# A change to a kernel

A Trainium2 kernel in Tile. Each change is traced through the code before it is run; then its result is given, and at the end why.

## The inputs

From the reference program:

~~~python
D_MODEL = 2048
BATCH = 1
SEQ = 256
DEPTH = 2
D_MIX = D_MODEL
DIFF_WIDTH = D_MIX // 2
DIFF_HEAD_DIM = 128
DIFF_V_DIM = 2 * DIFF_HEAD_DIM
DIFF_HEADS = DIFF_WIDTH // DIFF_V_DIM
MLA_V = 128
MLA_HEADS = (D_MIX - DIFF_WIDTH) // MLA_V
MLA_NOPE = 128
MLA_ROPE = 64
Q_LORA = D_MODEL // 4
KV_LORA = D_MODEL // 8
D_FF = 4 * D_MODEL
NUM_BUCKETS = 32
MAX_DISTANCE = 128
ROPE_THETA = 10000.0
Q_BLOCK = 128
EPS = 1e-6
DIFF_Q_COLS = DIFF_HEADS * 2 * DIFF_HEAD_DIM
DIFF_K_COLS = DIFF_HEADS * 2 * DIFF_HEAD_DIM
DIFF_V_COLS = DIFF_HEADS * DIFF_V_DIM
OFF_DQ = 0
OFF_DK = OFF_DQ + DIFF_Q_COLS
OFF_DV = OFF_DK + DIFF_K_COLS
OFF_CQ = OFF_DV + DIFF_V_COLS
OFF_CKV = OFF_CQ + Q_LORA
OFF_KR = OFF_CKV + KV_LORA
IN_COLS = OFF_KR + MLA_ROPE
kernel_name = "hybrid_diffattn_mla_encoder"
_drawn_inputs = setup_inputs
def setup_inputs(seed: int = 0) -> dict:
    key = jax.random.key(seed)
    ks = jax.random.split(key, 24)
    f32 = jnp.float32
    def nrm(k, shape, scale):
        return jax.random.normal(k, shape, f32) * scale
    x = jax.random.normal(ks[0], (BATCH, SEQ, D_MODEL), f32)
    c = jax.random.normal(ks[1], (BATCH, D_MODEL), f32)
    offset = jax.random.randint(ks[2], (BATCH,), 0, 1024, dtype=jnp.int32)
    positions = (offset[:, None] + jnp.arange(SEQ, dtype=jnp.int32)[None, :]).astype(jnp.int32)
    return {
        "x": x,
        "c": c,
        "positions": positions,
        "rel_bias_table": nrm(ks[3], (NUM_BUCKETS, DIFF_HEADS), 0.5),
        "w_ada": nrm(ks[4], (DEPTH, D_MODEL, 6 * D_MODEL), D_MODEL ** -0.5),
        "b_ada": nrm(ks[5], (DEPTH, 6 * D_MODEL), 0.02),
        "w_in": nrm(ks[6], (DEPTH, D_MODEL, IN_COLS), D_MODEL ** -0.5),
        "diff_lambda_q1": nrm(ks[7], (DEPTH, DIFF_HEAD_DIM), 0.1),
        "diff_lambda_k1": nrm(ks[8], (DEPTH, DIFF_HEAD_DIM), 0.1),
        "diff_lambda_q2": nrm(ks[9], (DEPTH, DIFF_HEAD_DIM), 0.1),
        "diff_lambda_k2": nrm(ks[10], (DEPTH, DIFF_HEAD_DIM), 0.1),
        "diff_subln_g": 1.0 + nrm(ks[11], (DEPTH, DIFF_V_DIM), 0.02),
        "q_norm_g": 1.0 + nrm(ks[12], (DEPTH, Q_LORA), 0.02),
        "w_uq": nrm(ks[13], (DEPTH, Q_LORA, MLA_HEADS * (MLA_NOPE + MLA_ROPE)), Q_LORA ** -0.5),
        "kv_norm_g": 1.0 + nrm(ks[14], (DEPTH, KV_LORA), 0.02),
        "w_ukv": nrm(ks[15], (DEPTH, KV_LORA, MLA_HEADS * (MLA_NOPE + MLA_V)), KV_LORA ** -0.5),
        "w_o": nrm(ks[16], (DEPTH, D_MIX, D_MODEL), D_MIX ** -0.5),
        "w_mlp_in": nrm(ks[17], (DEPTH, D_MODEL, D_FF), D_MODEL ** -0.5),
        "w_mlp_out": nrm(ks[18], (DEPTH, D_FF, D_MODEL), D_FF ** -0.5),
        "final_norm_g": 1.0 + nrm(ks[19], (D_MODEL,), 0.02),
    }
def setup_inputs(seed=0):
    import zlib
    import numpy as np
    out = dict(_drawn_inputs(seed))
    spreads = {}
    factors = {'diff_lambda_k1': 8.0,
     'diff_lambda_q2': 4.538,
     'diff_subln_g': 7.15,
     'q_norm_g': 8.0,
     'kv_norm_g': 8.0,
     'final_norm_g': 2.942}
    for name, (base, spread) in spreads.items():
        noise = np.random.default_rng([zlib.crc32(name.encode()), seed]).standard_normal(out[name].shape)
        drawn = base * np.exp(spread * noise) if base else spread * noise
        out[name] = __import__('jax').numpy.asarray(drawn.astype(out[name].dtype))
    for name, factor in factors.items():
        out[name] = (out[name] * factor).astype(out[name].dtype)
    return out
~~~

## The kernel

This version passes the check below. Parts that the changes do not touch are left out, as marked.

~~~python
import math
from contextlib import ExitStack
import numpy as np
import concourse.bass as bass
from concourse import mybir
from concourse.masks import make_identity
F32 = mybir.dt.float32
F32R = mybir.dt.float32r
I32 = mybir.dt.int32
AF = mybir.ActivationFunctionType
ALU = mybir.AluOpType
AX = mybir.AxisListType
P = 128
T = 256
D = 2048
NK = D // P
# ... lines 17 to 19 left out
DFF = 8192
NFB = DFF // D
EPS = 1e-6
INV_D = 1.0 / D
# ... lines 24 to 49 left out
def two_pi_parts():
    parts, rest = [], 2.0 * math.pi
    for _ in range(6):
        e = math.floor(math.log2(rest))
        q = 2.0 ** (e - 5)
        part = math.floor(rest / q) * q
        parts.append(part)
        rest -= part
    parts.append(rest)
    return parts
def consts():
    c = np.zeros((P, NCONST), np.float32)
    p = np.arange(P)
    c[p, C_DELTA + p % 32] = 1.0
    c[p, C_PERM + (p ^ 32)] = 1.0
    for g in range(8):
        for r in range(4):
            b = 4 * g + r
            n = b % 16
            lo, hi = BUCKET_FROM[n], BUCKET_FROM[n + 1] - 1
            sign = -1.0 if b < 16 else 1.0
            rows = slice(32 * r, 32 * r + 32)
            if b == 16:
                c[rows, C_CB + g], c[rows, C_W2 + g] = 0.0, -1.0
            else:
                c[rows, C_CB + g] = -sign * (lo + hi) / 2.0
                c[rows, C_W2 + g] = ((hi - lo) / 2.0 + 0.25) ** 2
    c[:, C_ONE : C_ONE + 2] = 1.0
    c[:32, C_ONE + 1] = 0.0
    c[:, C_FREQ] = np.asarray(INV_FREQ, np.float32)[p % 32]
    c[:, C_SGN] = np.where(p % 64 < 32, -1.0, 1.0)
# ... lines 81 to 88 stand in the diff
        self.nc, self.tc, self.io = tc.nc, tc, io
        pool = lambda name, bufs, **k: ctx.enter_context(tc.tile_pool(name=name, bufs=bufs, **k))
        self.cp = pool("cp", 1)
        self.wp = pool("wp", 4)
        self.up = pool("up", 40)
        self.tp = pool("tp", 6)
        self.sp = pool("sp", 8)
        self.pp = pool("pp", 8, space=bass.MemoryType.PSUM)
        self.dp = pool("dp", 1, space=bass.MemoryType.DRAM)
        self.ada_todo, self.ada_here, self.rate, self.credit = [], [], 0.0, 0.0
        self.sums, self.by_act, self.by_dve = [], [], []
        self.bias_out = None
        self.quiet = False
        self.n = 0
    def name(self, s):
        self.n += 1
        return f"{s}_{self.n}"
    def u(self, name, dt=F32):
        return self.up.tile([P, 2, T], dt, tag="u", name=self.name(name))
    def t(self, name, dt=F32):
        return self.tp.tile([P, 2, T], dt, tag="t", name=self.name(name))
    def s(self, name, n=2):
        return self.sp.tile([P, n], F32, tag=f"s{n}", name=self.name(name), bufs=8 if n < P else 1)
    def bank(self, name):
        return self.pp.tile([P, 2, T], F32, tag="b", name=self.name(name))
    def weights(self, src, width=2048, order=None):
        raw = self.raw(src, width)
        half = width // 2
        out = []
        for i in range(2):
            w, ins = self.part(raw, i, half, order and order[1], order and order[0])
            out.append(w)
        self.more_ada(ins)
        return out
    def part(self, raw, i, half, after=None, hi_after=None):
        v = raw[:, i * half : (i + 1) * half]
        hi = self.wp.tile([P, half], F32R, tag="hi", name=self.name("hi"), bufs=4)
        lo = self.wp.tile([P, half], F32R, tag="lo", name=self.name("lo"), bufs=4)
        ins = self.nc.scalar.activation(hi, v, AF.Copy)
        if hi_after is not None:
            self.behind(ins, hi_after)
        ins = self.nc.vector.tensor_tensor(lo, v, hi.bitcast(F32), ALU.subtract)
        if after is not None:
            self.behind(ins, after)
        return (hi, lo), ins
    def more_ada(self, after):
# ... lines 135 to 137 left out
        self.credit += self.rate
# ... lines 139 to 145 left out
    def parts(self, name):
        v = self.u(name, F32R)
        return v[:, 0], v[:, 1], v.rearrange("p a b -> p (a b)")
    def split(self, val, name, wide=False):
# ... lines 150 to 154 left out
        out = [self.parts(name) for _ in range(2)]
        for i, (hi, lo, _) in enumerate(out):
# ... lines 157 to 159 left out
    def mac(self, ps, w, c, m, x, first, last, shared=False, after=None):
        mm = self.nc.tensor.matmul
        hi, lo = w[0][:, c : c + m], w[1][:, c : c + m]
        ins = mm(ps, hi, x[0], start=first, stop=False, skip_group_check=shared)
        if after is not None:
            self.behind(ins, after)
        mm(ps, hi, x[1], start=False, stop=False, skip_group_check=shared)
        self.last_mac = mm(ps, lo, x[0], start=False, stop=last, skip_group_check=shared)
    def tile_cols(self, ps, src, xs, m=P):
        nk = len(xs)
        w = self.weights(src, nk * m)
        per = nk // 2
        for k in range(nk):
            self.mac(ps, w[k // per], (k % per) * m, m, xs[k], k == 0, k == nk - 1)
    def wides(self, srcs, xs):
        mm = self.nc.tensor.matmul
        nk = len(xs)
        per = nk // 2
        tiles = [(self.bank("ps"), self.weights(src, nk * P)) for src in srcs]
        part = lambda w, k, j: w[k // per][j][:, (k % per) * P : (k % per) * P + P]
        for ps, w in tiles:
            for k, x in enumerate(xs):
                mm(ps.rearrange("p a b -> p (a b)"), part(w, k, 0), x[2], start=k == 0, stop=False)
        for ps, w in tiles:
            for k, x in enumerate(xs):
                mm(ps[:, 0], part(w, k, 1), x[0], start=False, stop=k == nk - 1)
        return [ps for ps, _ in tiles]
    def pair(self, srcs, xs):
        ps = self.bank("ps")
        for j, src in enumerate(srcs):
            self.tile_cols(ps[:, j], src, xs)
# ... lines 191 to 193 left out
    def by_k_weights(self, srcs, n, whole, order=None):
        out = []
        for src in srcs:
# ... lines 197 to 201 left out
            else:
                w = self.weights(src, 2 * half, order)
            out.append((w, half))
        return out
    def by_k(self, banks, blocks, xs, k0, nk, n=4, whole=None, apart=False):
        for b, (w, half) in enumerate(blocks):
            for i in range(len(w) * half // (n * P)):
                k = k0 + i
                for j in range(n):
                    tile = n * b + j
                    ps, last = banks[tile // 2][:, tile % 2], k == nk - 1 and tile % 2 == 1
                    c = (i * n + j) * P
                    first = k == 0 and tile % 2 == 0
                    if whole:
                        v = w[c // half][:, c % half : c % half + P]
                        self.nc.tensor.matmul(ps, v, whole[k], start=first, stop=last, skip_group_check=True)
                    else:
                        other = self.last_mac if apart and b and i == 0 else None
                        self.mac(ps, w[c // half], c % half, P, xs[k], first, last, True, other)
    def wide_by_k(self, banks, blocks, xs, k0, nk):
        mm = self.nc.tensor.matmul
        n = len(banks)
        (w, half), = blocks
        groups = [range(n)] if k0 else [range(n // 2), range(n // 2, n)]
        last = None
        for g in groups:
            for i in range(2 * half // (n * P)):
                k = k0 + i
                x, _, both = xs[k]
                part = lambda j, h: w[(i * n + j) * P // half][h][:, (i * n + j) * P % half :][:, :P]
                for h in (1, 0) if k == 0 else (0, 1):
                    for j in g:
                        ps = banks[j]
# ... lines 235 to 239 left out
                        if last is not None:
                            self.behind(ins, last)
            last = ins
    def tokens_by_k(self, pss, w, xs, first, last):
        mm = self.nc.tensor.matmul
        for k, (x, (hi, lo)) in enumerate(zip(xs, w)):
            for t in range(2):
                xh, xl = (v[:, t * P : (t + 1) * P] for v in x[:2])
                ps = pss[t].rearrange("p a b -> p (a b)")
                mm(ps, xh, hi, start=first and k == 0, stop=False)
                mm(ps, xh, lo, start=False, stop=False)
                mm(ps, xl, hi, start=False, stop=last and k == len(xs) - 1)
    def rows_by_k(self, pss, w, xs, kq, ts=(0, 1)):
        mm = self.nc.tensor.matmul
        part = lambda i, h: w[i // 2][h][:, i % 2 * 512 : i % 2 * 512 + 512]
        for h in range(2):
            for i in range(4):
                for t in ts:
                    ps = pss[t].rearrange("p a b -> p (a b)")
                    c = slice(t * P, (t + 1) * P)
                    xh, xl, _ = xs[4 * kq + i]
                    if h == 0:
                        mm(ps, xh[:, c], part(i, 0), start=kq == 0 and i == 0, stop=False)
                        mm(ps, xl[:, c], part(i, 0), start=False, stop=False)
                    else:
                        self.last_mm = mm(ps, xh[:, c], part(i, 1), start=False, stop=kq == 3 and i == 3)
    def rows(self, src, xs, c, last=False):
        pss = [self.bank("pr") for _ in range(2)]
        for kq in range(2 if last else 4):
            if last and kq == 1:
                self.first_squares()
            self.rows_by_k(pss, self.weights(src[c, kq]), xs, kq)
        if last:
            self.quiet = True
            w = [self.weights(src[c, kq]) for kq in (2, 3)]
            for t in range(2):
                for kq in (2, 3):
                    self.rows_by_k(pss, w[kq - 2], xs, kq, (t,))
        return pss
    def small(self, src, xs, n):
        w = self.weights(src)
        nk = len(xs)
        per = nk // 2
        for j in range(n):
            if j % 2 == 0:
                ps = self.bank("pss")
            for k in range(nk):
                self.mac(ps[:, j % 2], w[k // per], (k % per) * n * P + j * P, P, xs[k], k == 0, k == nk - 1)
            if j % 2:
                yield ps
    def copy(self, ps, name, scale=1.0):
        t = self.u(name)
        self.nc.scalar.activation(t, ps, AF.Copy, scale=scale)
        return t
    def ada_plan(self):
        self.mod, self.macc = {}, {}
        for l in range(DEPTH):
            for g in range(6):
                self.mod[l, g] = self.cp.tile([P, NK], F32, name=f"mod{l}{g}")
                self.macc[l, g] = self.cp.tile([P, NK], F32, name=f"macc{l}{g}")
# ... lines 300 to 303 left out
    def ada_load(self):
        w = self.wp.tile([P, D], F32, tag="raw", name=self.name("ada"), bufs=5)
        l, g, i = self.ada_todo.pop(0)
        self.nc.sync.dma_start(w, self.io["w_ada"][l, NK * g + i])
# ... lines 308 to 314 left out
    def ada_sums(self, after=None):
        nc = self.nc
        for w, l, g, i in self.ada_here:
# ... lines 318 to 321 left out
            if after is not None:
                self.behind(ins, after)
            self.sums.append(ins)
            n = 1 if (l, i) in ((0, 0), (0, 1)) and g < 2 else 2
            if i % 2 or n == 1:
                c = slice(i + 1 - n, i + 1)
                v = V_BADA + 96 * l + NK * g + i + 1
# ... lines 329 to 345 left out
    def setup(self):
        nc, io, cp = self.nc, self.io, self.cp
        self.ada_plan()
        self.cond = cp.tile([P, D], F32, name="cond")
        ck = cp.tile([P, NK], F32, name="ck")
# ... lines 351 to 357 left out
        for h in range(2):
            for t in range(2):
                xt[t][h] = self.wp.tile([P, D // 2], F32, tag=("hi", "lo")[h], name=self.name("xt"), bufs=4)
                q = nc.scalar if (h, t) == (1, 0) else nc.sync
                ins = q.dma_start(xt[t][h], io["x"][t, :, D // 2 * h : D // 2 * h + D // 2])
                if q is nc.scalar:
# ... lines 364 to 383 left out
        self.x = cp.tile([P, NK, T], F32, name="x")
        self.xr = self.x.rearrange("p (a b) c -> p a (b c)", a=2)
        tot = self.sp.tile([P, 2, 2], F32, tag="s22", name="xsq")
        for h in range(2):
            for t in range(2):
                junk = self.bias[:, 2 * t : 2 * t + 2].rearrange("p a b c -> p (a b c)")
                ins = nc.scalar.activation(junk, xt[t][h], AF.Square, accum_out=tot[:, h, t : t + 1])
                self.behind(ins, cond_act)
        def turn(n, after=None, later=False):
# ... lines 393 to 399 left out
            def copy(after):
                ins = nc.scalar.activation(self.x[:, k : k + 2], ps, AF.Copy)
                if after is not None:
                    self.behind(ins, after)
            return copy if later else copy(after)
        return tot, turn
# ... lines 406 to 415 left out
        ps = self.bank("pl")[:, 0, :4]
# ... lines 417 to 460 left out
    def bias_rel(self, a, after=None):
# ... lines 462 to 464 left out
        for t in range(2):
# ... lines 466 to 468 left out
            if after is not None:
# ... lines 470 to 492 left out
    def bias_part(self, a):
        nc = self.nc
        lh, ll = self.bt[2:]
        ps = self.bank("pb")
        out = ps.rearrange("p a b -> p (a b)")
        for i, (g, oh) in enumerate(self.marks):
# ... lines 499 to 532 left out
    def sumsq(self, acc, val, alone=False):
# ... lines 534 to 540 left out
        if acc is None:
# ... lines 542 to 548 left out
    def rstd(self, acc, n, warm=False, after=None):
        nc = self.nc
        bank = self.bank("pn")
        ps, r = bank[:, 0, :2], self.s("rms")
        acc = acc[:2] + acc[3:]
        for i, a in enumerate(acc):
# ... lines 555 to 563 left out
        if after is not None:
# ... lines 565 to 568 left out
    def spread(self, out, r, tot, n):
        nc = self.nc
        self.last_sqrt = nc.scalar.activation(r, tot, AF.Sqrt, bias=self.eps, scale=1.0 / n)
# ... lines 572 to 578 left out
    def warm(self, ps, a, n, after=None):
        for _ in range(n):
            ins = self.nc.tensor.matmul(ps, self.ident, a[:, :P], start=True, stop=True)
            if after is not None:
# ... lines 583 to 589 left out
    def scaled(self, f, k, sh, sc, whole, between=None):
        nc = self.nc
        out = [self.parts("h") for _ in range(2)]
        for i, (hi, lo, _) in enumerate(out):
# ... lines 594 to 599 left out
        for i, (hi, lo, _) in enumerate(out):
            ins = nc.scalar.activation(hi, f[:, i], AF.Copy)
        if whole is not None:
            whole += [f[:, 0], f[:, 1]]
        def lows(after=None):
            for i, (hi, lo, _) in enumerate(out):
                low = nc.vector.tensor_tensor(lo, f[:, i], hi.bitcast(F32), ALU.subtract)
                if after is not None:
                    self.behind(low, after)
        return out, lows, ins
    def modulated(self, x, r, k, sh, sc, after=None, act=None):
        nc = self.nc
        t = self.t("ht")
        out = [self.parts("h") for _ in range(2)]
        for i, (hi, lo, _) in enumerate(out):
            c = slice(k + i, k + i + 1)
            ins = nc.vector.scalar_tensor_tensor(t[:, i], x[:, i], sc[:, c], r, ALU.mult, ALU.mult)
            if after is not None:
                self.behind(ins, after[0])
            self.last_h = nc.scalar.activation(hi, t[:, i], AF.Identity, bias=sh[:, c])
            if after is not None:
                self.behind(self.last_h, after[1])
            if act is not None:
# ... lines 623 to 630 left out
    def latent(self, vals, g, acc=None):
# ... lines 632 to 634 left out
        for b, v in enumerate(vals):
# ... lines 636 to 641 left out
    def norm_then_by_k(self, l, sh, sc, src):
        nc = self.nc
        end = self.last_mm
        raws = [self.raw(src[0, b], 1536) for b in range(2 - l)]
        parts = [self.part(raws[0], i, 768)[0] for i in range(2)]
        r, rb = self.s("rms"), self.bank("pn")[:, 0]
        x = [self.turned(0, end)]
# ... lines 649 to 661 left out
        h, gate, banks = [], None, None
        for p in range(8):
# ... lines 664 to 669 left out
            if p == 0:
                x += [self.turn_out(ps, False, self.last_h) for ps in late]
                banks = self.open_banks(6)
                gate = ins, self.last_turn
                for i in range(2, 2 * len(raws)):
                    w, ins = self.part(raws[i // 2], i % 2, 768, ins)
                    parts.append(w)
                blocks = [(parts[2 * b : 2 * b + 2], 768) for b in range(len(raws))]
            else:
                order = (self.last_h, ins) if p == 1 else None
                blocks = self.by_k_weights([src[p, b] for b in range(2 - l)], 6, False, order)
            if l == 0:
                self.by_k(banks, blocks, h, k, NK, 6, apart=p == 0)
            else:
                self.wide_by_k(banks, blocks, h, k, NK)
        return h, banks
    def first_norm_then_by_k(self, acc, src, n, fill, early):
# ... lines 687 to 697 left out
        self.behind(self.sums[0], self.last_rel)
        turned = [turn(i, later=True) for i in range(2)]
        ps, r, s = self.bank("pn")[:, 1], self.tp.tile([P, T], F32, tag="t", name=self.name("rstd")), self.s("rms")
        sum_x = nc.vector.tensor_tensor(s, acc[:, 0], acc[:, 1], ALU.add)
        low = self.last_low()
        root = self.spread(ps, s, s, D)
        for copy in turned:
            copy(self.last_sqrt)
        self.behind(sum_x, self.sums[0])
        self.behind(low, sum_x)
        self.behind(root, low)
        self.behind(self.sums[1], root)
# ... lines 710 to 712 left out
        banks = self.open_banks(2 * n)
        h, whole, made = [], [], []
        sh, sc = self.mod[0, 0], self.mod[0, 1]
        def ready(p):
# ... lines 717 to 721 left out
            self.behind(self.sums[-1], self.last_norm)
# ... lines 723 to 726 left out
        def first():
# ... lines 728 to 737 left out
        lows, blocks = first()
        for p in range(8):
            if p:
                blocks = self.by_k_weights([src[p, b] for b in range(2)], 2 * n, p < WHOLE)
# ... lines 742 to 749 left out
            if p < 7:
                lows = ready(p + 1)
                for ins in self.by_dve:
                    self.behind(ins, self.sums[-2])
                    self.behind(self.sums[-1], ins)
            if p == 0:
                for i in range(2):
                    self.by_k(banks, [([w[i]], 6 * P) for w, _ in blocks], h, i, NK, 2 * n, whole)
            else:
                self.by_k(banks, blocks, h, 2 * p, NK, 2 * n, whole if p < WHOLE else None)
# ... lines 760 to 770 left out
        return h, banks
    def layer(self, l, acc=None):
        nc, io = self.nc, self.io
# ... lines 774 to 777 left out
        def next_by_k(kqs):
            def f(h, whole=()):
                if not later:
                    later.extend(self.open_banks(2))
                for kq in kqs:
                    f32 = whole if 4 * kq + 4 <= len(whole) else None
                    blocks = self.by_k_weights([io["w_d"][l, kq]], 4, f32)
                    self.by_k(later, blocks, h, 4 * kq, NK, 4, f32)
            return f
        if l == 0:
            early = {p: next_by_k(kqs) for p, kqs in EARLY.items()}
            h, banks = self.first_norm_then_by_k(acc, io["w_a"], 3, fill, early)
        else:
            self.rate = RATE_K1
            h, banks = self.norm_then_by_k(l, 0, 1, io["w_a1"])
            nc.gpsimd.dma_start(self.row, self.bias_kept)
        done = sum(len(k) for k in EARLY.values()) if l == 0 else 0
        self.rate = RATE_A0 if l == 0 else RATE_A1
        if l == 0:
            cqr = [self.copy(ps, "cqr") for ps in banks[:2]]
            ckr = self.copy(banks[2], "ckr")
        else:
            cqr = [self.joined(banks[i : i + 2], self.u("cqr")) for i in (0, 2)]
            ckr = self.joined(banks[4:], self.u("ckr"))
# ... lines 802 to 809 left out
        def col(i, out, scale):
            def f():
                if l:
                    if i % 2 == 0:
                        ps = self.wides([io["w_t"][l, i + j] for j in range(2)], h)
                        out.append(self.joined(ps, self.u("k"), scale))
# ... lines 816 to 832 left out
        def up_v():
            w = self.weights(io["w_uv"][l])
            for cg in range(2):
                pss = [self.bank("pv") for _ in range(2)]
                self.tokens_by_k(pss, [[z[:, 512 * cg : 512 * cg + 512] for z in y] for y in w], ckv, True, True)
                vm.append([self.copy(ps, "vm") for ps in pss])
        def val(cg, kq):
            def f():
                if kq == 0:
                    self.pv = [self.bank("pv") for _ in range(2)]
                w = self.weights(io["w_dv"][l, cg, kq])
                w = [[z[:, 512 * j : 512 * j + 512] for z in y] for y in w for j in range(2)]
                self.tokens_by_k(self.pv, w, h[4 * kq : 4 * kq + 4], kq == 0, kq == 3)
                if kq == 3:
# ... lines 847 to 859 left out
        if l == 0:
            next_by_k(range(done, 4))(h)
            q += [self.copy(ps, "q", qs) for ps in banks[3:]]
        else:
            for i in range(0, 6, 2):
                q.append(self.joined(self.wides([io["w_q1"][i + j] for j in range(2)], h), self.u("q"), qs))
            later = self.open_banks(4)
            for kq in range(4):
                self.wide_by_k(later, self.by_k_weights([io["w_d"][l, kq]], 4, None), h, 4 * kq, NK)
# ... lines 869 to 872 left out
        else:
            kk.append(self.joined(later[:2], self.u("k"), -1.0))
            q.append(self.joined(later[2:], self.u("q"), qs))
        acc = None
        if l:
            self.rate = RATE_C1
# ... lines 879 to 881 left out
        for n, (i, dst, scale) in enumerate(order):
# ... lines 883 to 887 left out
        if l:
            self.rate = RATE_A2
        vals = [val(cg, kq) for cg in range(2) for kq in range(4)]
# ... lines 891 to 907 left out
        turn(2)()
        for f in mla[1:3]:
            f()
        up_q(1)
        turn(3)()
        for f in mla[3:6]:
            f()
        self.rate = RATE_V1 if l else RATE_V
        self.interleave(
            vals,
            mla[6:] + [av[0][0], av[1][0]],
        )
        self.rate = RATE_O1 if l else RATE_A0
        self.gate(l, 2)
        pss = [self.bank("pr") for _ in range(2)]
        self.rows_by_k(pss, self.weights(io["w_o"][l, 0, 0]), self.mo, 0)
        for f in (av[0][1], av[1][1], av[2][0], av[3][0]):
            f()
        self.rows_by_k(pss, self.weights(io["w_o"][l, 0, 1]), self.mo, 1)
        av[2][1]()
        av[3][1]()
        o = self.mo + o
        for kq in (2, 3):
            self.rows_by_k(pss, self.weights(io["w_o"][l, 0, kq]), o, kq)
        self.updates(pss, 0, True)
        for c in range(1, 4):
            self.updates(self.rows(io["w_o"][l], o, c, c == 3), c, True)
        self.quiet = False
        self.rate = RATE_K1 if l else RATE_K
        h, banks = self.norm_then_by_k(l, 3, 4, io["w_m0"] if l == 0 else io["w_m01"])
# ... lines 938 to 944 stand in the diff
        self.quiet = False
# ... lines 946 to 952 stand in the diff
                ps = self.wides([io["w_m10"][NK * fb + m + j - 12] for j in range(2)], h)
                for b in banks:
                    hid += self.relu2(b)
                banks = []
                hid += self.relu2(self.joined(ps, self.t("sum")))
# ... lines 958 to 1021 stand in the diff
                    wh, wl = (v[:, 512 * (c ^ i) : 512 * (c ^ i) + 512] for v in w[i])
                    for t in range(2):
                        xh, xl = (v[:, t * P : (t + 1) * P] for v in xs[k][:2])
                        mm(pss[c][t], xh, wh, start=k == 0, stop=False)
                        mm(pss[c][t], xl, wh, start=False, stop=False)
                        mm(pss[c][t], xh, wl, start=False, stop=k == last)
        for c in range(2):
            for t in range(2):
                y = flat(halves[c][t])
                self.nc.vector.tensor_tensor(y, pss[c][t], y, ALU.add)
    def seven(self, src, parts, r, sums, first, last):
        nc = self.nc
        add = nc.vector.tensor_tensor
        flat = lambda v: v.rearrange("p a b -> p (a b)")
        s = flat(self.t("comb"))
        (a11, a12), (a21, a22) = [[r[:, k, P * t : P * t + P] for k in range(2)] for t in range(2)]
        q = [s[:, P * i : P * i + P] for i in range(4)]
        add(q[2], a11, a21, ALU.subtract)
        add(q[0], a21, a22, ALU.add)
        add(q[1], q[0], a11, ALU.subtract)
        add(q[3], a12, q[1], ALU.subtract)
        hi, lo = flat(self.u("sh", F32R)), flat(self.u("sl", F32R))
        nc.scalar.activation(hi, s, AF.Copy)
        add(lo, s, hi.bitcast(F32), ALU.subtract)
        s1, s2, s3, s4 = [[v[:, P * i : P * i + P] for v in (hi, lo)] for i in range(4)]
        (h11, h12), (_, h22) = [[[v[:, P * t : P * t + P] for v in z[:2]] for z in parts] for t in range(2)]
        st = {}
        def product(x, w, i, p):
            ps = flat(sums[p - 1])
            wh, wl = (v[:, 512 * i : 512 * i + 512] for v in w)
            nc.tensor.matmul(ps, x[0], wh, start=first, stop=False)
            nc.tensor.matmul(ps, x[0], wl, start=False, stop=False)
            nc.tensor.matmul(ps, x[1], wh, start=False, stop=last)
        def five():
            if first:
                sums.extend(self.bank("pp") for _ in range(7))
            raw = self.raw(src, 2048)
            comb = self.wp.tile([P, 2048], F32, tag="raw", name=self.name("comb"), bufs=5)
            add(comb[:, :1024], raw[:, 512:1536], raw[:, :1024], ALU.subtract)
            add(comb[:, 1024:1536], raw[:, 1024:1536], comb[:, :512], ALU.subtract)
            add(comb[:, 1536:], comb[:, 1024:1536], raw[:, 1536:], ALU.subtract)
            w = self.part(raw, 0, 512)[0]
            product(h11, w, 0, 1)
            w = self.part(raw, 1, 1024)[0]
            product(h12, w, 1, 2)
            product(s4, w, 0, 3)
            w = self.part(comb, 0, 1024)[0]
            product(s1, w, 0, 5)
            product(s3, w, 1, 7)
            st["comb"] = comb
        def two():
            w = self.part(st["comb"], 1, 1024)[0]
            product(s2, w, 0, 6)
            product(h22, w, 1, 4)
        return [five, two]
    def four(self, sums):
        add = self.nc.vector.tensor_tensor
        p1, p2, p3, p4, p5, p6, p7 = sums
        c11, c12, c21, c22 = [self.t("y") for _ in range(4)]
        def first():
# ... lines 1082 to 1092 left out
        return first, [two, left, right], ([c11, c21], [c12, c22])
# ... lines 1094 to 1096 left out
    def final(self, pss, c):
        nc, fg = self.nc, self.cond
        if c == 0:
            nc.sync.dma_start(fg, self.io["fg"].broadcast_to([P, D]))
# ... lines 1101 to 1103 left out
        for t in range(2):
            self.update(pss[t].rearrange("p a b -> p (a b)"), t, c)
# ... lines 1106 to 1112 left out
        for t in range(2):
            r = self.rr[:, t : t + 1]
            parts = [self.xs_of(t, i) for i in range(4)]
            outs = [self.io["out"][t, :, 512 * i : 512 * i + 512] for i in range(4)]
            ins = nc.vector.tensor_scalar(parts[2], parts[2], r, None, ALU.mult)
            self.behind(ins, ready[1] if t else self.last_x)
            nc.sync.dma_start(outs[2], parts[2])
            other = nc.vector.scalar_tensor_tensor(parts[3], parts[3], r, fg[:, cols], ALU.mult, ALU.mult)
# ... lines 1121 to 1123 left out
            nc.sync.dma_start(outs[3], parts[3])
            for i in range(2):
                nc.scalar.activation(parts[i], parts[i], AF.Copy, scale=r)
                (nc.scalar if t else nc.sync).dma_start(outs[i], parts[i])
    def interleave(self, heavy, light):
        n, done = len(heavy), 0
        for i, f in enumerate(heavy):
            f()
            upto = (i + 1) * len(light) // n
            for g in light[done:upto]:
                g()
            done = upto
    def gate(self, l, g):
        self.ada_need(l, g, NK - 1)
        d = self.dp.tile([NK, P], F32, name=f"gate{l}{g}")
        ps, m = self.bank("pg")[:NK, 0, :P], self.s("modT", P)
        self.nc.tensor.transpose(ps, self.mod[l, g], self.ident)
        self.nc.scalar.activation(m[:NK], ps, AF.Copy)
        self.nc.gpsimd.dma_start(d, m[:NK])
        flat = d.rearrange("k p -> (k p)").unsqueeze(0)
        self.nc.gpsimd.dma_start(self.row, flat.broadcast_to([P, D]))
    def xs_of(self, t, c):
        return self.xr[:, t, 512 * c : 512 * c + 512]
    def update(self, y, t, c):
        nc = self.nc
        tmp = self.t("yg").rearrange("p a b -> p (a b)")
        nc.vector.tensor_tensor(tmp, y, self.row[:, 512 * c : 512 * c + 512], ALU.mult)
        x = self.xs_of(t, c)
        self.last_x = nc.vector.tensor_tensor(x, x, tmp, ALU.add)
    def updates(self, pss, c, last=False):
        for t in range(2):
            self.update(pss[t].rearrange("p a b -> p (a b)"), t, c)
            if last:
                self.squares(t, c)
    def squares(self, t, c):
        if (t, c) == (0, 0):
            self.tot, self.base = self.s("xsq", 8), self.s("base", 2)
        junk = self.t("sq").rearrange("p a b -> p (a b)")
        self.last_square = self.nc.scalar.activation(
            junk, self.xs_of(t, c), AF.Square, accum_out=self.tot[:, 4 * t + c : 4 * t + c + 1]
        )
    def first_squares(self):
        nc, b = self.nc, self.base
        v = self.tot.rearrange("p (t c) -> p t c", t=2)
        nc.vector.tensor_tensor(b, v[:, :, 0], v[:, :, 1], ALU.add)
        nc.vector.tensor_tensor(b, b, v[:, :, 2], ALU.add)
        nc.vector.tensor_scalar(b, b, INV_D, EPS, ALU.mult, ALU.add)
    def roots(self, r, t):
        root = self.nc.scalar.activation(
            r[:, t : t + 1], self.tot[:, 4 * t + 3 : 4 * t + 4], AF.Sqrt, bias=self.base[:, t : t + 1], scale=INV_D
        )
        return root, self.nc.vector.reciprocal(r[:, t : t + 1], r[:, t : t + 1])
    def spread_one(self, out, r, t, after):
        self.last_spread = self.nc.tensor.matmul(
            out[:, t * P : (t + 1) * P], r[:, t : t + 1].broadcast_to([P, P]), self.ident,
            start=True, stop=True, skip_group_check=True,
        )
        self.behind(self.last_spread, after)
    def turn_in(self, p, after):
        ps = self.bank("tx")
        for i in range(2):
            k = 2 * p + i
            for t in range(2):
                ins = self.nc.tensor.transpose(
                    ps[:, i, t * P : (t + 1) * P], self.xr[:, t, k * P : (k + 1) * P], self.ident
                )
                self.behind(ins, after)
        self.last_turned = ins
        return ps
    def turn_out(self, ps, by_dve, behind):
        x = self.u("xT")
        if by_dve:
            ins = self.nc.vector.tensor_copy(x, ps)
        else:
            ins = self.nc.scalar.activation(x, ps, AF.Copy)
        if behind is not None:
            self.behind(ins, behind)
        self.last_turn = ins
        return x
    def turned(self, p, after, by_dve=False, behind=None):
        return self.turn_out(self.turn_in(p, after), by_dve, behind)
    def joined(self, ps, out, scale=1.0):
        for i in range(2):
            self.join(ps[i], out[:, i], scale)
        return out
    def join(self, ps, t, scale=1.0):
        self.nc.scalar.activation(t, ps[:, 0], AF.Copy, scale=scale)
        self.nc.vector.scalar_tensor_tensor(t, ps[:, 1], scale, t, ALU.mult, ALU.add)
    def relu2(self, ps):
        return self.split(self.relu(ps), "hid", True)
# ... lines 1214 to 1233 left out
        ps = self.bank("pqr")
# ... lines 1235 to 1276 left out
    def softmax_parts(self, s, least):
        nc = self.nc
        tot, r = self.s("tot"), self.s("r")
        for t in range(2):
            nc.scalar.activation(
                s[:, t], s[:, t], AF.Exp, bias=least[:, t : t + 1], scale=-1.0, accum_out=tot[:, t : t + 1]
            )
        nc.vector.reciprocal(r, tot)
# ... lines 1285 to 1312 left out
    def diff_steps(self, l, hd, at, v, out):
        nc = self.nc
        st = {}
        def values():
            po = self.bank("po")
            junk, tot, r = self.t("osq"), self.s("otot"), self.s("or")
# ... lines 1319 to 1325 left out
            for t in range(2):
                nc.scalar.activation(junk[:, t], po[:, t], AF.Square, accum_out=tot[:, t : t + 1])
            nc.scalar.activation(r, tot, AF.Sqrt, bias=self.eps, scale=1.0 / 256.0)
# ... lines 1329 to 1333 left out
        def turn():
            o = st["o"]
            pt = self.bank("pot")
            both = [self.parts("do") for _ in range(2)]
# ... lines 1338 to 1340 left out
            for d, (hi, lo, _) in enumerate(both):
# ... lines 1342 to 1346 left out
    def mla_steps(self, l, hm, qn, qr, kn, vm):
        nc = self.nc
        st = {}
        def scores():
            ps = self.bank("psm")
            s, mx = self.t("sm"), self.s("mxm")
            for t in range(2):
                c = slice(t * P, (t + 1) * P)
                rope = qr[hm // 4][hm % 2][:, (hm // 2) % 2, c]
                if l:
                    steps = [(rope, self.kr[:, 0]), (rope, self.kr[:, 1])]
                else:
                    steps = [(rope, self.kr[:, hm % 2])]
                steps.insert(len(steps) * t, (qn[hm // 2][:, hm % 2, c], kn[hm // 2][:, hm % 2]))
                for i, (w, x) in enumerate(steps):
                    nc.tensor.matmul(ps[:, t], w, x, start=i == 0, stop=i == len(steps) - 1)
# ... lines 1363 to 1385 left out
def _ktiles(w):
    k, n = w.shape
    return np.ascontiguousarray(w.reshape(k // P, P, n // P, P).transpose(2, 1, 0, 3)).reshape(n // P, P, k)
def _kquarters(w, c=512, per=4):
    k = w.shape[0] // P
    return np.ascontiguousarray(w.reshape(k // per, per, P, c).transpose(0, 2, 1, 3)).reshape(k // per, P, per * c)
def _kcols(w):
    return np.stack([_kquarters(np.ascontiguousarray(w[:, 512 * c : 512 * c + 512])) for c in range(w.shape[1] // 512)])
def _kblocks(w):
    b = w.reshape(-1, 2, P, 2, 512)
    return np.ascontiguousarray(np.concatenate([b[:, 0, :, 0], b[:, 0, :, 1], b[:, 1, :, 1], b[:, 1, :, 0]], 2))
def _layout(i):
    f = {k: np.asarray(v) for k, v in i.items()}
    a = {}
    a["x"] = np.ascontiguousarray(f["x"][0].reshape(2, P, D))
    a["ck"] = np.ascontiguousarray(f["c"].reshape(NK, P).T)
    pos = f["positions"][0]
    order = [j + 4 * t for j in range(4) for t in range(2)]
    posq = np.tile(pos.reshape(8, 32).T, (4, 1))[:, order]
    a["pos"] = np.ascontiguousarray(np.concatenate([np.broadcast_to(pos, (P, T)), posq], 1))
# ... lines 1406 to 1411 left out
    vec += [np.stack([f[f"diff_lambda_{a}{j}"][l] for a in "qk" for l in range(2) for j in (1, 2)], 1)]
    vec += [np.repeat(f["rel_bias_table"].reshape(8, 4, HD).transpose(1, 0, 2).reshape(4, 32), 32, 0)]
    a["vec"] = np.ascontiguousarray(np.concatenate(vec, 1))
    assert a["vec"].shape == (P, NVEC)
    a["fg"] = f["final_norm_g"].reshape(1, D)
    a["w_ada"] = np.ascontiguousarray(f["w_ada"].transpose(0, 2, 1)).reshape(2, 96, P, D)
    keep = {k: [] for k in ("w_d", "w_t", "w_kr", "w_dv", "w_uq", "w_uk", "w_uv", "w_o", "w_m2")}
    for l in range(2):
        w = f["w_in"][l]
        first = np.concatenate([w[:, 3072:3840], w[:, :768]], 1)
        if l == 0:
            a["w_a"] = np.stack([_kquarters(np.ascontiguousarray(first[:, 768 * j : 768 * j + 768]), 768, 2) for j in range(2)], 1)
        else:
            a["w_a1"] = _kquarters(np.ascontiguousarray(first[:, :768]), 768, 2)[:, None]
            a["w_q1"] = _ktiles(np.ascontiguousarray(first[:, 768:]))
        keep["w_t"].append(_ktiles(np.ascontiguousarray(w[:, 1280:2048])))
        keep["w_d"].append(_kquarters(np.concatenate([w[:, 1024:1280], w[:, 768:1024]], 1)))
        keep["w_kr"].append(_ktiles(np.concatenate([w[:, 3840:3904], w[:, 3872:3904], w[:, 3840:3872]], 1))[0])
        keep["w_dv"].append(np.stack([_kquarters(w[:, 2048 + 512 * g : 2560 + 512 * g]) for g in range(2)]))
        w = f["w_uq"][l].reshape(512, HM, 192)
        nope, rope = w[:, :, :128].reshape(512, 1024), w[:, :, 128:].reshape(512, 512)
        keep["w_uq"].append(np.concatenate([_kquarters(np.ascontiguousarray(z)) for z in (nope[:, :512], nope[:, 512:], rope)]))
        w = f["w_ukv"][l].reshape(256, HM, 256)
        keep["w_uk"].append(_kquarters(np.ascontiguousarray(w[:, :, :128]).reshape(256, 1024), 1024, 2)[0])
        keep["w_uv"].append(_kquarters(np.ascontiguousarray(w[:, :, 128:]).reshape(256, 1024), 1024, 2)[0])
        w = np.concatenate([f["w_o"][l][1024:], f["w_o"][l][:1024]])
        keep["w_o"].append(_kcols(w))
        w = f["w_mlp_in"][l]
        if l == 0:
            a["w_m0"] = np.stack([_kquarters(np.ascontiguousarray(w[:, 768 * j : 768 * j + 768]), 768, 2) for j in range(2)], 1)
        else:
# ... lines 1443 to 1449 stand in the diff
def kernel(**inputs):
    import concourse.bacc as bacc
    import concourse.tile as tile
    from concourse.bass_utils import run_bass_kernel_spmd
    nc = bacc.Bacc("TRN2", target_bir_lowering=False, num_devices=1)
    arrays, io = {}, {}
    for name, a in _layout(inputs).items():
        arrays[f"in_{name}"] = a
        io[name] = nc.dram_tensor(f"in_{name}", a.shape, mybir.dt.from_np(a.dtype), kind="ExternalInput").ap()
    io["out"] = nc.dram_tensor("out_y", (2, P, D), F32, kind="ExternalOutput").ap()
    with tile.TileContext(nc) as tc, ExitStack() as ctx:
        Trunk(ctx, tc, io).run()
    r = run_bass_kernel_spmd(nc, [arrays], core_ids=[0])
    y = r.results[0]["out_y"]
    return np.ascontiguousarray(y).reshape(1, T, D)
~~~

## The check

Each version is built for the chip and then run in the instruction-level simulator with its race detector on. The run must end, and the outputs must be finite and agree with the reference within bounds. A version can fail by a data race, a semaphore race, a deadlock, NaN or inf, wrong values, a read of memory that it has not written, or a refusal by the build. The simulator fills memory that was never written with NaN and refuses most reads of bytes that still belong to an earlier tile. Tile gives a tile its slot at its first write; tiles of one tag take their slots in the order in which the code first writes them, while other ready work may be reordered; a deadlock over slots is found when the kernel is built. The race detector takes semaphore waits and drains, with what follows from them, as order. Queue order serves between TensorE's matmuls and transposes, except in the row-tile case below; on another engine it does not order a compute instruction's write after an earlier compute instruction's read, whatever the distance. It also counts as data races, when nothing orders them, two engines on one PSUM bank and 32-partition quadrant, reads included; two matmuls from different row tiles of one tiling mode into one bank and quadrant; and two Pool instructions in which different Q7 cores both read or both write the same 16 partitions, the cores being counted from each operand's start partition. A wait on an engine's compute instruction covers its earlier compute instructions. Most reads of SBUF or PSUM bytes last written under another tensor's name are refused, padding included.

## Change 1, to the kernel above

~~~diff
--- before.py
+++ after.py
@@ -81,8 +81,9 @@
     return c
 EARLY = {4: (0, 1), 6: (2,)}
 WHOLE = 6
-RATE_A0, RATE_V, RATE_K, RATE_M = 1.1, 1.6, 0.6, 0.7
-RATE_K1, RATE_A1, RATE_C1, RATE_A2, RATE_V1, RATE_O1 = 0.0, 0.7, 0.25, 0.4, 1.1, 0.75
+RATE_A0, RATE_V, RATE_K, RATE_M = 1.1, 1.6, 0.6, 0.75
+RATE_P = 1.0
+RATE_K1, RATE_A1, RATE_C1, RATE_A2, RATE_V1, RATE_O1 = 0.0, 0.8, 0.3, 0.4, 1.2, 0.8
 FILL = "0|1|2|3||||rlm"
 class Trunk:
     def __init__(self, ctx, tc, io):
@@ -938,7 +939,7 @@
         self.rate = RATE_M
         if l:
             for fb in range(NFB):
-                self.block_by_seven(fb, h, banks)
+                self.block_by_seven(1, fb, fb, h, banks, len(banks))
                 banks = []
         else:
             self.mlp(h, banks)
@@ -946,7 +947,7 @@
     def mlp(self, h, banks):
         io = self.io
         late = []
-        for fb in range(NFB):
+        for fb in range(NFB - 1):
             hid = []
             done = 0 if fb else 12
             for m in range(done, NK, 2):
@@ -958,64 +959,76 @@
             if fb == 1:
                 self.gate(0, 5)
             for c in range(4):
-                pss = self.rows(io["w_m2"][0, fb], hid, c, fb == NFB - 1 and c == 3)
+                pss = self.rows(io["w_m2"][0, fb], hid, c)
                 if fb == 0:
                     late += [self.copy(ps, "y") for ps in pss]
                 else:
                     if late:
                         pss = [self.added(late.pop(0), ps) for ps in pss]
-                    self.updates(pss, c, fb == NFB - 1)
-    def block_by_seven(self, fb, h, banks):
+                    self.updates(pss, c)
+        self.block_by_seven(0, NFB - 1, NFB, h, [], NK // 2)
+    def block_by_seven(self, l, fb, b, h, banks, plain):
         io = self.io
         hid, steps, sums = [], [], []
-        plain = len(banks)
+        first = NK * fb - (6 if l else 12)
+        if l == 0:
+            self.rate = RATE_P
         for m in range(0, plain, 2):
-            hid += self.relu2(self.joined(banks[m : m + 2], self.t("sum")))
+            ps = banks[m : m + 2] or self.wides([io["w_m10"][first + m + j] for j in range(2)], h)
+            hid += self.relu2(self.joined(ps, self.t("sum")))
+        if l == 0:
+            self.rate = 0.0
         for m in range(plain, NK, 2):
             both = self.t("sum")
             for j in range(2):
-                ps = self.wides([io["w_m11"][NK * fb + m + j - 6]], h)[0]
+                ps = self.wides([io[f"w_m1{l}"][first + m + j]], h)[0]
                 self.join(ps, both[:, j])
                 if m > plain + 2:
                     steps.pop(0)()
             r = self.relu(both)
             parts = self.split(r, "hid", True)
             hid += parts
-            steps += self.seven(io["w_ms"][fb, m // 2], parts, r, sums, m == plain, m == NK - 2)
+            steps += self.seven(io["w_ms"][b, m // 2], parts, r, sums, m == plain, m == NK - 2)
         for f in steps:
             f()
-        if fb == 0:
+        if l == 0:
+            self.rate = RATE_M
+        elif fb == 0:
             self.gate(1, 5)
         end = fb == NFB - 1
-        done = self.final if end else self.updates
+        if end and l == 0:
+            done = lambda pss, c: self.updates(pss, c, True)
+        else:
+            done = self.final if end else self.updates
         first, adds, halves = self.four(sums)
         first()
         light = adds + [lambda c=c: done(halves[c], c) for c in range(2)]
         pss = [self.bank("pr") for _ in range(2)]
         for kq in range(4):
-            self.rows_by_k(pss, self.weights(io["w_m2"][1, fb, 2, kq]), hid, kq)
+            self.rows_by_k(pss, self.weights(io["w_m2"][l, fb, 2, kq]), hid, kq)
             if kq < 3 or not plain:
                 light.pop(0)()
         done(pss, 2)
         if plain:
-            self.both_by_k([self.weights(io["w_ms"][fb, m // 2]) for m in range(0, plain, 2)], hid, halves)
+            self.both_by_k(b, plain // 2, hid, halves)
             light.pop(0)()
         if end:
             light.pop(0)()
-            pss = self.rows(io["w_m2"][1, fb], hid, 3, True)
+            pss = self.rows(io["w_m2"][l, fb], hid, 3, True)
         else:
             pss = [self.bank("pr") for _ in range(2)]
             for kq in range(4):
-                self.rows_by_k(pss, self.weights(io["w_m2"][1, fb, 3, kq]), hid, kq)
+                self.rows_by_k(pss, self.weights(io["w_m2"][l, fb, 3, kq]), hid, kq)
                 if light:
                     light.pop(0)()
         done(pss, 3)
-    def both_by_k(self, ws, xs, halves):
+    def both_by_k(self, b, n, xs, halves):
         mm = self.nc.tensor.matmul
         flat = lambda v: v.rearrange("p a b -> p (a b)")
         pss = [[flat(self.bank("pr")) for _ in range(2)] for _ in range(2)]
-        last = 2 * len(ws) - 1
-        for j, w in enumerate(ws):
+        last = 2 * n - 1
+        for j in range(n):
+            w = self.weights(self.io["w_ms"][b, j])
             for i in range(2):
                 k = 2 * j + i
                 for c in range(2):
@@ -1443,7 +1456,8 @@
             a["w_m01"] = _kquarters(np.ascontiguousarray(w[:, :768]), 768, 2)[:, None]
         a[f"w_m1{l}"] = _ktiles(np.ascontiguousarray(w[:, 1536 - 768 * l :]))
         keep["w_m2"].append(np.stack([_kcols(f["w_mlp_out"][l][D * b : D * b + D]) for b in range(NFB)]))
-    a["w_ms"] = np.stack([_kblocks(f["w_mlp_out"][1][D * b : D * b + D, :1024]) for b in range(NFB)])
+    blocks = [(1, b) for b in range(NFB)] + [(0, NFB - 1)]
+    a["w_ms"] = np.stack([_kblocks(f["w_mlp_out"][l][D * b : D * b + D, :1024]) for l, b in blocks])
     for k, v in keep.items():
         a[k] = np.stack(v)
     return a
~~~

### Trace

1. The diff, hunk by hunk.
 - Constants: `RATE_M`, `RATE_A1`, `RATE_C1`, `RATE_V1` and `RATE_O1` change and `RATE_P` is new. They pace the `ada` loads on the `raw` tag.
 - `layer`: the call becomes `block_by_seven(1, fb, fb, h, banks, len(banks))`.
 - `mlp`: the loop stops at `NFB - 1`. Block 3 of layer 0 goes to `block_by_seven(0, 3, 4, h, [], 8)`. `rows` and `updates` lose their last-block flags.
 - `block_by_seven`: adds `l`, `b` and `plain`; indices into `w_m1{l}`, `w_ms` and `w_m2`; banks from `wides`; a lambda `done` that passes `True` to `updates`; `end` can now hold with `plain` nonzero.
 - `both_by_k`: loads its weights inside its loop (tags `raw`, `hi`, `lo`).
 - `_layout`: `w_ms` grows from 4 to 5 blocks.

2. Weight indices. For layer 0, `first = NK * fb - 12` = 36. `w_m10` holds (8192 - 1536) / 128 = 52 tiles. The plain trips read 36 + m + j: 36, 37 at m = 0 and 42, 43 at m = 6. The seven trips start at 44 and end at m = 14, j = 1 with 51, the last tile. For layer 1, `first` = -6 at fb = 0, but m < 6 takes `banks`, so m = 6 reads index 0; fb = 3 ends at 42 + 15 = 57 of 58 tiles. All are in bounds.

3. `w_ms`. `blocks` is (1,0), (1,1), (1,2), (1,3), (0,3), so index 4 is layer 0, rows 6144 to 8191. `_kblocks` gives 2048 / 256 = 8 entries, and m // 2 runs to 7. The comprehension's own `l` and `b` select the layer. The values match what block 3 needs.

4. `ps = banks[m : m + 2] or self.wides(...)`. With `banks = []` the slice is empty, so `wides` gives two banks, which `joined` indexes as `ps[0]` and `ps[1]`. Do these collide with the seven `sums` banks? `sums.extend(self.bank("pp") for _ in range(7))` runs inside `five`, popped only from m > plain + 2, which is after the plain trips. Later trips call `wides` with one source, so 7 + 1 = 8 banks. This fits.

5. Accumulation flags: `seven(..., m == plain, m == NK - 2)` with plain = 8 gives first at m = 8 and last at m = 14. The four pairs 8, 10, 12, 14 go through the seven products, and pairs 0 to 6 go through `both_by_k(b, 4, hid, halves)`, where k runs 0 to 7 and `last` = 7. Every hid tile is counted once for columns 0 to 1023.

6. `up` slots. h takes 16 tiles and hid takes 16; `late` is emptied in fb = 1, so 8 of the 40 remain for `sh` and `sl`, two per seven pair. Layer 1 has the same 32 held. The `t` tag has 6: the four `y` tiles, plus `yg` and `sq` in `updates(..., True)`, make 6. No cycle shows here.

7. `both_by_k` weights. Each trip calls `self.weights`, taking one `raw` and two `hi`/`lo` pairs of four, and the matmuls that free them are in the same trip. Banks: four `pr`, with the two of column 2 released once `done(pss, 2)` has read them. This closes.

8. Order of `done`. `four` returns `[two, left, right]` as `adds`, so `light` is two, left, right, done(0), done(1). In the loop over kq with `if kq < 3 or not plain`, trips 0, 1 and 2 pop two, left and right. Trip 3 has plain = 8 and pops nothing. Then `done(pss, 2)` runs. After `both_by_k`, `light.pop(0)()` runs done(0); then `if end:` runs done(1). Then `rows(..., 3, True)` and `done(pss, 3)`. The column order is 2, 0, 1, 3.

9. Does `updates` with `True` accept that order? The old `mlp` called it with c = 0, 1, 2, 3. `squares` reads: `if (t, c) == (0, 0): self.tot, self.base = self.s("xsq", 8), self.s("base", 2)`. The new tile is therefore made only when column 0 is reached. Tracing layer 0, block 3:
 - c = 2, t = 0 and 1: `accum_out=self.tot[:, 4 * t + c ...]` writes columns 2 and 6 of the `self.tot` left from the attention half of layer 0, made by `self.updates(pss, 0, True)` after `w_o`.
 - c = 0, t = 0: a new `self.tot` is made; columns 0 and 4 are written.
 - c = 1: columns 1 and 5 are written.
 Columns 2 and 6 of the new tile have no writer.

10. Who reads them? `rows` with `last=True` calls `self.first_squares()` at kq == 1, before `done(pss, 3)`. It does `tensor_tensor(b, v[:, :, 0], v[:, :, 1], ALU.add)`, which is sound, and then `tensor_tensor(b, b, v[:, :, 2], ALU.add)`. With `rearrange("p (t c) -> p t c", t=2)`, `v[:, :, 2]` is exactly columns 2 and 6. Could anything else fill them? `squares`, `updates` and `first_squares` stand whole, and none clears the tile. A write to the old tile object does not name the new tile.

11. Could the new `s8` tile land in the old tile's slot and find the sums there? The tag has 8 buffers. A fresh slot holds unwritten NaN; a reused slot holds bytes of the earlier tile, which the simulator refuses. Neither yields the intended sums. No schedule changes this, because the tile that each instruction names is fixed as the code is written.

12. Downstream, `base` becomes the bias of the `Sqrt` in `roots`, so with NaN the whole of layer 1 would be NaN. Layer 1's last block calls `self.final`, whose handling of squares lies partly in left-out lines; it was already called in the order 2, 0, 1, 3 there and does not alter this finding.

13. Remaining places. `self.rate = 0.0` during the sevens keeps new `ada` credit from building beside `comb`; the bodies of `more_ada` and `ada_need` are left out. `self.gate(1, 5)` stays under `elif fb == 0` for layer 1, and layer 0's gate 5 stays at fb == 1 in `mlp`, before block 3's updates. No earlier fault shows.

14. Weighing. Indices, layout, banks and slots close. The column order 2, 0, 1, 3 against a tile created at column 0 leaves columns 2 and 6 of the new `self.tot` unwritten, and `first_squares` reads them on every schedule. The forecast is a failure at that read of never-written memory (or an earlier tile's bytes), with NaN only as its consequence.

Verdict before the run: it reads memory that it has not written, or goes out of bounds (chance of passing: 3 in 100).

### Result

The version read memory that it had not written, or went out of bounds.

~~~text
RuntimeError: Attempt to read data for sbuf tensor xsq_1766_9630 (id: 1604) accessed memory that's uninitialized
~~~

## Trying a fix

Steps 9 to 11 found it: `xsq_1766_9630` (id 1604) is, most likely, the `xsq` tile `squares` remakes at layer 0's column 0. The repair must make it at column 2, first there. Layer 1's last block has `plain` 0, hence order 0, 2, 1, 3, not step 12's.

~~~diff
--- before.py
+++ after.py
@@ -998,5 +998,5 @@
         end = fb == NFB - 1
         if end and l == 0:
-            done = lambda pss, c: self.updates(pss, c, True)
+            done = lambda pss, c: self.updates(pss, c, True, 2)
         else:
             done = self.final if end else self.updates
@@ -1164,11 +1164,11 @@
         x = self.xs_of(t, c)
         self.last_x = nc.vector.tensor_tensor(x, x, tmp, ALU.add)
-    def updates(self, pss, c, last=False):
+    def updates(self, pss, c, last=False, lead=0):
         for t in range(2):
             self.update(pss[t].rearrange("p a b -> p (a b)"), t, c)
             if last:
-                self.squares(t, c)
-    def squares(self, t, c):
-        if (t, c) == (0, 0):
+                self.squares(t, c, lead)
+    def squares(self, t, c, lead=0):
+        if (t, c) == (0, lead):
             self.tot, self.base = self.s("xsq", 8), self.s("base", 2)
         junk = self.t("sq").rearrange("p a b -> p (a b)")
~~~

Layer 0's last block now makes `tot` at column 2; columns 0 and 1 join it before `first_squares`, and column 3 before `roots`. Other callers keep `lead=0`. No tile or slot is added, since the same `xsq` is only made earlier. The remaining risk is a fault in layer 1 that the stop hid, such as a race around the new pacing or the seven products' rounding; the build had already passed, so success is likely. Chance of passing: 86 in 100.

The patched version passed the check.

The run confirms that the read is cured and that no later fault in the check was hidden behind it; the patched version was not run on a chip. Every partial sum that `first_squares` adds now lies in the tile it names. No order is added and no part of the change is given up. The literal 2 in the lambda still ties the tile to the column order and must follow it if that order changes.

## Why change 1 failed

The rule, from code and message: for most reads, those of `first_squares` included, every column read must have been written in that same tile. In the passing kernel, block 3 of layer 0 went through `mlp`, whose columns ran 0, 1, 2, 3, so the tile made at column 0 received them all.

A chip could be harmed (not run): by the code, `base` would take leftover bytes instead of two partial sums, so the norm would be wrong, unless the new tile happened to take the old tile's slot, where column 2 had just left those two sums.

The trace in hindsight. The real cause was reached. Steps 8 to 10 decided it: the order 2, 0, 1, 3, the tile made at column 0, and the read of columns 2 and 6.

Step 12 is false where it says `final` "was already called in the order 2, 0, 1, 3 there". Layer 1's last block has `banks` empty, so `not plain` lets kq = 3 pop done(0) before `done(pss, 2)`. Any nonzero `plain` puts column 2 first: 6 in layer 1's block 0, whose `updates` takes no squares, and 8 here, where it does.

Step 12 also touches left-out lines of `final`, and step 13 those of `more_ada` and `ada_need`; neither carries the verdict. The result settles that the read is refused as uninitialized. The patched version passes once column 2 makes the tile, which bears the cause out.

To carry over. When a change sends a block through another path that visits columns in a different order, check every helper that creates its accumulator at a fixed index, and follow which tile object each earlier column wrote to.
